# A change to a kernel

A Trainium2 kernel in Tile. Each change is traced through the code before it is run; then its result is given, and at the end why.

## The inputs

From the reference program:

~~~python
D_MODEL = 2048
BATCH = 1
SEQ = 256
DEPTH = 1
PLE_DIM = 256
MIX_WIDTH = D_MODEL
N_HEADS = 8
QK_NOPE_DIM = 128
QK_ROPE_DIM = 64
V_HEAD_DIM = 128
QK_HEAD_DIM = QK_NOPE_DIM + QK_ROPE_DIM
Q_LORA = 512
KV_LORA = 256
ATTN_WIDTH = N_HEADS * V_HEAD_DIM
ROPE_THETA = 10000.0
Q_BLOCK = 128
SSM_WIDTH = MIX_WIDTH - ATTN_WIDTH
SSM_GROUP = 16
SSM_GROUPS = SSM_WIDTH // SSM_GROUP
SSM_STATE = 64
DT_MIN = 1e-3
DT_MAX = 1e-1
N_IN = Q_LORA + KV_LORA + QK_ROPE_DIM + SSM_WIDTH
D_FF = int(math.ceil((8 * D_MODEL / 3) / 256) * 256)
EPS = 1e-6
kernel_name = "hybrid_mla_s5_parallel_heads"
_first_inputs = setup_inputs
_narrow_inputs = setup_inputs
~~~

The reference program's inputs, by name, type and shape:

~~~text
x: float32 [1, 256, 2048]
p: float32 [1, 1, 256, 256]
positions: int32 [1, 256]
g_mix_norm: float32 [1, 2048]
w_in: float32 [1, 2048, 1856]
g_q_lora: float32 [1, 512]
w_uq: float32 [1, 512, 1536]
g_kv_lora: float32 [1, 256]
w_ukv: float32 [1, 256, 2048]
g_q_head: float32 [1, 192]
g_k_head: float32 [1, 192]
lam_re: float32 [1, 64, 64]
lam_im: float32 [1, 64, 64]
log_dt: float32 [1, 64]
b_re: float32 [1, 64, 64, 16]
b_im: float32 [1, 64, 64, 16]
c_re: float32 [1, 64, 16, 64]
c_im: float32 [1, 64, 16, 64]
d_skip: float32 [1, 64, 16]
w_glu: float32 [1, 1024, 1024]
b_glu: float32 [1, 1024]
g_out_attn: float32 [1, 1024]
g_out_ssm: float32 [1, 1024]
w_o: float32 [1, 2048, 2048]
g_ffn_norm: float32 [1, 2048]
w_gate: float32 [1, 2048, 5632]
w_up: float32 [1, 2048, 5632]
w_down: float32 [1, 5632, 2048]
g_ple_norm: float32 [1, 2048]
w_ple_gate: float32 [1, 2048, 2048]
w_ple_proj: float32 [1, 256, 2048]
~~~

## The kernel

This version passes the check below. Parts that the changes do not touch are left out, as marked.

~~~python
import math
from collections import deque
from contextlib import ExitStack
import numpy as np
import concourse.bass as bass
import concourse.tile as tile
from concourse import mybir
from concourse._compat import with_exitstack
F32 = mybir.dt.float32
F32R = mybir.dt.float32r
I32 = mybir.dt.int32
AF = mybir.ActivationFunctionType
ALU = mybir.AluOpType
AX = mybir.AxisListType
D = 2048
TOK = 256
# ... lines 17 to 31 left out
C_MASK, C_MEXP, C_A8 = 0, 128, 384
N_C = 392
class Slots:
    def __init__(self, pool, tags):
        self.pool, self.free, self.own = pool, deque(tags), {}
    def try_get(self, shape, name, dtype=F32):
        if not self.free:
            return None
        tag = self.free.popleft()
        t = self.pool.tile(shape, dtype, tag=tag, name=name)
        self.own[id(t)] = (tag, t)
        return t
    def held(self):
        return [x[1].tensor.name for x in self.own.values()]
    def get(self, shape, name, dtype=F32):
        n = 0
        while True:
            t = self.try_get(shape, name, dtype)
            if t is not None:
                return t
            n += 1
            if n > 2000:
                raise RuntimeError(f"no slot for {name}: {self.held()}")
            yield None
    def get_n(self, n, shape, name, dtype=F32):
        k = 0
        while len(self.free) < n:
            k += 1
            if k > 2000:
                raise RuntimeError(f"no {n} slots for {name}: {self.held()}")
            yield None
        return [self.try_get(shape, name, dtype) for _ in range(n)]
    def put(self, *ts):
        for t in ts:
            tag, _ = self.own.pop(id(t))
            self.free.append(tag)
class Sched:
    SLACK = 2.5
    def __init__(self):
        self.tasks, self.flags = [], set()
        self.pe = self.dve = self.act = 0.0
    def add(self, gen, prio=1):
        if prio == 0:
            for v in gen:
                if v is None:
                    break
            else:
                return
        self.tasks.append([prio, gen])
        self.tasks.sort(key=lambda x: x[0])
    def room(self):
        return self.dve < self.pe + self.SLACK and self.act < self.pe + self.SLACK
    def step(self):
        self.dve = max(self.dve, self.pe - 3.0)
        self.act = max(self.act, self.pe - 3.0)
        for item in list(self.tasks):
            while item[0] == 0 or self.room():
                try:
                    v = next(item[1])
                except StopIteration:
                    self.tasks.remove(item)
                    break
                if v is None:
                    break
    def until(self, flag):
        n = 0
        while flag not in self.flags:
            self.step()
            self.pe += 1.0
            n += 1
            if n > 2000:
                raise RuntimeError(f"{flag} never comes")
class Weights:
    RAW, PART = 3, 4
# ... lines 106 to 112 stand in the diff
            ids.append(len(self.chunks))
            self.chunks.append((w, k, c0, n))
        return ids
    def load_to(self, i):
        while self.n_dma <= min(i, len(self.chunks) - 1):
            w, k, c0, n = self.chunks[self.n_dma]
            t = self.pool.tile([128, 2, n], F32, tag="raw", bufs=self.RAW, name="w_raw")
            self.nc.sync.dma_start(
                out=t, in_=w[k * 128:(k + 2) * 128, c0:c0 + n].rearrange("(k p) n -> p k n", p=128)
            )
            self.raw[self.n_dma] = t
            self.n_dma += 1
            for out, in_ in self.extra.pop(self.n_dma, ()):
                self.nc.sync.dma_start(out=out, in_=in_)
    def split_to(self, i):
        while self.n_split <= min(i, len(self.chunks) - 1):
# ... lines 129 to 134 stand in the diff
            self.nc.vector.tensor_tensor(out=lo, in0=raw, in1=hi.bitcast(F32), op=ALU.subtract)
            s = self.sched
            s.act += 2 * n * 0.83e-3 + 0.19
            s.dve = max(s.dve + 2 * n * 1.05e-3 + 0.06, s.act)
            self.part[self.n_split] = (hi, lo, s.dve)
            self.n_split += 1
    def take(self, i):
        self.split_to(i + self.PART - 1)
        self.load_to(i + self.PART - 1 + self.RAW)
        hi, lo, t = self.part.pop(i)
        self.sched.pe = max(self.sched.pe, t)
        return hi, lo
@with_exitstack
# ... lines 148 to 154 stand in the diff
    nc = tc.nc
    V, A, T = nc.vector, nc.scalar, nc.tensor
    big = ctx.enter_context(tc.tile_pool(name="big", bufs=1))
    wts = ctx.enter_context(tc.tile_pool(name="wts", bufs=1))
    con = ctx.enter_context(tc.tile_pool(name="con", bufs=1))
    sml = ctx.enter_context(tc.tile_pool(name="sml", bufs=2))
# ... lines 161 to 168 stand in the diff
    blk = {}
    blk["zq"] = W.block(w_in, 0, 16, 0, 512)
    blk["zkv"] = W.block(w_in, 0, 16, 512, 320)
    blk["uq"], blk["ukv"] = [], []
    for g in range(2):
# ... lines 174 to 187 stand in the diff
        while True:
            t = S.try_get(shape, name, dtype)
            if t is not None:
                return t
            sched.step()
            sched.pe += 1.0
            n += 1
            if n > 2000:
                raise RuntimeError(f"no slot for {name}: {S.held()}")
    def wait_n(n, shape, name, dtype=F32):
        return [wait_get(shape, name, dtype) for _ in range(n)]
    gc = con.tile([128, N_G], F32, name="gc")
    ident = con.tile([128, 128], F32, name="ident")
    id_r = con.tile([128, 128], F32R, name="id_r")
    mask_r = con.tile([128, 128], F32R, name="mask_r")
    ones = con.tile([128, 1], F32, name="ones")
    half_pi = con.tile([128, 1], F32, name="half_pi")
    gqk = con.tile([128, 1], F32, name="gqk")
    b_half = con.tile([128, 8], F32, name="b_half")
    g_os = con.tile([128, 8], F32, name="g_os")
    def stat(name, *dims):
        return con.tile([128, *dims], F32, name=name)
    rx, rx2, fq, fq2, fk, fk2 = (stat(n, 2) for n in ("rx", "rx2", "fq", "fq2", "fk", "fk2"))
    r_a, r_s, r_f, r_p = (stat(n, 2) for n in ("r_a", "r_s", "r_f", "r_p"))
    ss_z, ss_kv, ss_kr = (stat(n, 2) for n in ("ss_z", "ss_kv", "ss_kr"))
    ss_x = stat("ss_x", 2, 2)
    ss_f, ss_p = stat("ss_f", 4, 2), stat("ss_p", 4, 2)
    ss_qk = stat("ss_qk", 2, 2, NH)
    s_qk = stat("s_qk", 2, 2, NH)
    kr_s = stat("kr_s", 2, NH)
# ... lines 218 to 225 left out
        return any(a.tensor.name.startswith(("acc", "pp_")) for a in aps)
    def tt(o, a, b, op=ALU.mult):
        V.tensor_tensor(out=o, in0=a, in1=b, op=op)
        sched.dve += size(o) * 1.05e-3 + 0.1
    def ts(o, a, s1, s2=None, op0=ALU.mult, op1=ALU.add):
        V.tensor_scalar(out=o, in0=a, scalar1=s1, scalar2=s2, op0=op0, **({} if s2 is None else {"op1": op1}))
        sched.dve += size(o) * 0.55e-3 + 0.1
# ... lines 233 to 235 left out
    def act(o, i, f, **k):
        A.activation(out=o, in_=i, func=f, **k)
        sched.act += size(o) * 0.83e-3 + 0.19 + 0.09 * sum(n in k for n in ("accum_out",))
    def mm(o, a, b, start, stop):
        T.matmul(out=o, lhsT=a, rhs=b, start=start, stop=stop)
    def small(n):
        sched.pe += n
# ... lines 243 to 248 left out
        for _ in range(3):
# ... lines 250 to 252 left out
    def split(hi, lo, src, g=None):
        if g is None:
            act(hi, src, AF.Copy)
            tt(lo, src, hi.bitcast(F32), ALU.subtract)
        else:
            act(hi, src, AF.Copy, scale=g)
            stt(lo, src, g, hi.bitcast(F32), ALU.mult, ALU.subtract)
    def transpose(o, i, idt=None):
        T.transpose(out=o, in_=i, identity=ident if idt is None else idt)
        small(0.11)
    def chunk(cid, accs, lhs, first, last):
        w, k, c0, n = W.chunks[cid]
        wh, wl = W.take(cid)
        for kk in range(2):
# ... lines 267 to 273 left out
    def accs2():
        return [psa.tile([128, 512], F32, tag="acc", bufs=4, name="acc") for _ in range(2)]
    def block(ids, lhs, need=None):
        accs = accs2()
        for i, cid in enumerate(ids):
            if need is not None:
                need(W.chunks[cid][1])
            chunk(cid, accs, lhs, i == 0, i == len(ids) - 1)
        return accs
    def pp_get(name):
        return PP.get([128, 512], "pp_" + name)
    def quarter(pt, i):
        return pt[:, i * 128:i * 128 + 128]
    def splits(*items):
        for hi, lo, src, g in items:
            if g is None:
                act(hi, src, AF.Copy)
            else:
                act(hi, src, AF.Copy, scale=g)
        yield None
        for hi, lo, src, g in items:
            if g is None:
                tt(lo, src, hi.bitcast(F32), ALU.subtract)
            else:
                stt(lo, src, g, hi.bitcast(F32), ALU.mult, ALU.subtract)
    st = {}
    def s5_params():
# ... lines 301 to 345 left out
        act(cm, cm, AF.Sin, scale=-1.0, bias=half_pi)
# ... lines 347 to 380 left out
        dtab = dram.tile([2, 128, 128], F32, name="dtab")
        nc.gpsimd.dma_start(out=dtab.rearrange("r p n -> p r n"), in_=tab)
        yield None
        keep = yield from S.get([128, 3, 256], "keep")
        ta, tb, mg4 = (keep[:, i] for i in range(3))
        f4, f8 = lr[:, :32], lr[:, 32:64]
        kk = mg1
        ts(f4, rm[:, 224:256], INV_2PI)
        ts(f8, f4, 8.0, MAGIC, ALU.mult, ALU.add)
        ts(f8, f8, -MAGIC, None, ALU.add)
        stt(f8, f4, 8.0, f8, ALU.mult, ALU.subtract)
        V.tensor_copy(mg4[:, 0:32], mgm[:, 224:256])
        for f, t in ((f8, ta), (f4, tb)):
            t_ = t.rearrange("p (g a) -> p g a", a=8)
            tt(t_, f[:, :, None].to_broadcast([128, 32, 8]), a8c[:, None, :].to_broadcast([128, 32, 8]))
            ts(kk, t, MAGIC, -MAGIC, ALU.add, ALU.add)
            tt(t, t, kk, ALU.subtract)
        st["keep"] = keep
        yield 1
        bc = st["c2"]
        cr2, ci2 = (bc[:, i].rearrange("p (g h) -> p g h", h=16) for i in range(2))
        pw = [q[:, 128:256].rearrange("p (l g) -> p g l", l=4)[:, :, :, None] for q in (prr, pri)]
        et = yield from S.get([128, 1024], "et")
# ... lines 404 to 419 stand in the diff
            yield 1
            tt(f1, crb, ai)
            yield 1
            tt(f0, f0, e, ALU.subtract)
            yield 1
            tt(e, cib, ar)
            yield 1
            tt(f1, f1, e, ALU.add)
            yield 1
        st["F"] = ff
        bb = yield from S.get_n(2, [128, 32, 32], "bb")
        for b_ in bb:
            nc.gpsimd.memset(b_, 0.0)
        br2, bi2 = (st["b2"][:, i].rearrange("p (g h) -> p g h", h=16) for i in range(2))
        cb = [c[:, 128:160, None].to_broadcast([128, 32, 16]) for c in (cre, cim)]
        e0, e1 = (et[:, 512 * i:512 * i + 512].rearrange("p (g h) -> p g h", h=16) for i in range(2))
# ... lines 436 to 438 left out
        for s in range(2):
            p = slice(64 * s, 64 * s + 64)
            tt(bb[0][p, :, 16 * s:16 * s + 16], e0[p], e1[p], ALU.subtract)
# ... lines 442 to 445 left out
        for s in range(2):
            p = slice(64 * s, 64 * s + 64)
            stt(bb[1][p, :, 16 * s:16 * s + 16], e0[p], -1.0, e1[p], ALU.mult, ALU.subtract)
        yield 1
        S.put(st["b2"], bc, st["cs"], *ws)
        sched.flags.add("params")
        kp = yield from pp_get("k")
        for g in range(32):
            rho, i = g // 16, g % 16
            ih, i8 = i // 8, i % 8
# ... lines 456 to 462 stand in the diff
                yield 1
        yield None
        kv = kp.rearrange("p (i e) -> p i e", i=8)
        ks = yield from S.get([128, 8, 64], "ks")
        act(ks, kv, AF.Copy)
        yield None
        tt(ks[:, :, 0:16], ks[:, :, 0:16], ddt, ALU.add)
        PP.put(kp)
        nc.gpsimd.dma_start(out=kflat[:, :, 48:112], in_=ks)
        S.put(ks, pr, *bb)
        yield 1
        ee = []
        for ih in range(2):
            tre, tim, bre, bim, ere = yield from S.get_n(5, [128, 1024], "e")
            for i, t in enumerate((bre, bim)):
                nc.gpsimd.dma_start(out=t, in_=bE[:, i, ih * 1024:ih * 1024 + 1024])
            for i, t in enumerate((tre, tim)):
                src = bass.AP(tensor=dtab.tensor, offset=dtab.offset + i * 16384 + ih * 1024,
                              ap=[[2048, 8], [0, 16], [1, 1024]])
                nc.gpsimd.dma_start(out=t, in_=src)
# ... lines 483 to 487 left out
            tt(et, tim, bim)
# ... lines 489 to 491 left out
            tt(ere, ere, et, ALU.subtract)
# ... lines 493 to 498 left out
            ee.append((ere, tre))
        st["E"] = ee
        S.put(et)
        mt = yield from S.get_n(2, [128, 8, 2, 64], "mt")
        KS = 8 * 112
        for rho in range(2):
            for ih in range(2):
                for s in range(2):
# ... lines 507 to 513 stand in the diff
        while "keep" not in st:
            yield None
        ta, tb, mg4 = (st["keep"][:, i] for i in range(3))
        ta, tb = (t.rearrange("p (g a) -> p g a", a=8) for t in (ta, tb))
        rot = []
        for rho in range(2):
            g = slice(16 * rho, 16 * rho + 16)
            cf, sf, dc = yield from S.get_n(3, [128, 1024], "rot")
            d3 = dc.rearrange("p (g c) -> p g c", c=64)
            act(d3, mg4[:, 16 * rho:16 * rho + 16, None].to_broadcast([128, 16, 64]), AF.Copy)
            tt(sf.rearrange("p (g a b) -> p g a b", a=8, b=8), ta[:, g, :, None].to_broadcast([128, 16, 8, 8]),
               tb[:, g, None, :].to_broadcast([128, 16, 8, 8]), ALU.add)
            yield 1
            ts(cf, sf, MAGIC, -MAGIC, ALU.add, ALU.add)
# ... lines 528 to 533 left out
            rot.append((cf, sf, dc))
        yield None
        for cf, sf, dc in rot:
            act(cf, cf, AF.Sin, scale=-SIN_SCALE, bias=half_pi)
            yield 1
            act(sf, sf, AF.Sin, scale=SIN_SCALE)
# ... lines 540 to 584 stand in the diff
            for iq in range(4):
                pv = yield from pp_get("v")
                for i4 in range(4):
                    i = 4 * iq + i4
# ... lines 589 to 596 stand in the diff
                vr, vi = pv[:, 0:256], pv[:, 256:512]
                tt(wre[:, h], cf[:, h], vr)
                tt(tm[0][:, h], sf[:, h], vi)
                tt(wim[:, h], cf[:, h], vi)
                tt(tm[1][:, h], sf[:, h], vr)
                PP.put(pv)
                yield 1
            tt(wre, wre, tm[0], ALU.add)
            yield 1
            tt(wim, wim, tm[1], ALU.subtract)
# ... lines 607 to 629 stand in the diff
            for w in (wre, wim):
                V.tensor_tensor_scan(out=w, data0=dc, data1=w, initial=0.0, op0=ALU.mult, op1=ALU.add)
                sched.dve += 1.2
                yield 1
            sre = yield from S.get([128, 16, 64], "sre")
            sim = wre.rearrange("p (g c) -> p g c", c=64)
            V.memset(sre[:, :, 0:1], 0.0)
            wr_, wi_, c_, s_, t_ = (q.rearrange("p (g c) -> p g c", c=64)[:, :, 0:63] for q in (wre, wim, cf, sf, tm[0]))
            o0, o1 = sre[:, :, 1:64], sim[:, :, 1:64]
# ... lines 639 to 647 left out
            yield 1
            stt(o1, t_, -1.0, wi_, ALU.mult, ALU.subtract)
            V.memset(sim[:, :, 0:1], 0.0)
# ... lines 651 to 713 stand in the diff
        V.tensor_copy(pf, rt["pos"])
        for t in range(2):
            ts(ang[:, t], rt["invf"], pf[:, t:t + 1])
        ts(kq, ang, INV_2PI, MAGIC, ALU.mult, ALU.add)
        ts(kq, kq, -MAGIC, None, ALU.add)
        for c in (P1, P2, P3, P4):
            stt(ang, kq, -c, ang)
        ts(ang, ang, PI_F, -PI_F, ALU.min, ALU.max)
# ... lines 722 to 724 left out
        act(co, co, AF.Sin, scale=-1.0, bias=half_pi)
        yield None
        for i, (g, tab) in enumerate(((0, co), (1, sn), (1, co), (0, sn), (2, co), (3, sn), (3, co), (2, sn))):
            tt(rt["tab"][:, i], tab, rt["g"][:, g:g + 1, :].to_broadcast([128, 2, 32]))
        sched.flags.add("rope")
        yield 1
    def rope(o, v, base, nh):
        rt = st["rope"]
        tb = [rt["tab"][:, base + i, :, None, :].to_broadcast([128, 2, nh, 32]) for i in range(4)]
# ... lines 734 to 749 left out
    def z_task(name, n, nk, zh, zl, g0, acc, ssum, extra):
# ... lines 751 to 758 left out
        for i0 in range(0, nk, 2):
            pt = yield from pp_get("z")
# ... lines 761 to 818 left out
    def head_pair(b):
# ... lines 820 to 832 left out
        for j, x_ in enumerate((q, k)):
            pt = yield from pp_get("qk")
# ... lines 835 to 842 left out
        pt = yield from pp_get("qk")
# ... lines 844 to 855 left out
    def head(b, d, qT, kT, rT, left):
# ... lines 857 to 861 left out
        pp = yield from pp_get("at")
# ... lines 863 to 936 left out
    def norm_task(xt, cb, ss, hi, lo, g0, flag):
        for t in range(2):
            pt = yield from pp_get("n")
            act(pt, xt(t, cb), AF.Square, accum_out=ss[:, cb, t:t + 1])
            PP.put(pt)
        for i0 in range(0, 4, 2):
            pt = yield from pp_get("n")
            for i in range(2):
                for t in range(2):
                    transpose(quarter(pt, 2 * i + t), xt(t, cb)[:, (i0 + i) * 128:(i0 + i) * 128 + 128])
            yield None
            yield from splits(*((hi[cb][:, i0 + i], lo[cb][:, i0 + i], pt[:, i * 256:i * 256 + 256],
                                 gc[:, g0 + 4 * cb + i0 + i:g0 + 4 * cb + i0 + i + 1]) for i in range(2)))
            PP.put(pt)
        sched.flags.add(f"{flag}{cb}")
        yield 1
    def total_rstd(r, ss):
        v = sml.tile([128, 2], F32, tag="sv", name="sv")
# ... lines 955 to 958 left out
        ts(v, v, 1.0 / D, EPS, ALU.mult, ALU.add)
        rsqrt(r, v, 2)
    def tiles4(hi, lo, k0=0):
        def lhs(k, t):
            k -= k0
            s = slice(128 * t, 128 * t + 128)
# ... lines 965 to 968 left out
    act(b_half[:, 0:1], ones, AF.Copy)
    nc.sync.dma_start(out=gc, in_=gains)
# ... lines 971 to 973 left out
    for q in range(4):
        for h in range(2):
            nc.sync.dma_start(out=xr[q][:, 2 * h:2 * h + 2, :], in_=xT[:, 4 * q + 2 * h:4 * q + 2 * h + 2, :])
            if q == 0:
# ... lines 978 to 983 stand in the diff
    pr = wait_get([128, 896], "prm")
# ... lines 985 to 990 stand in the diff
                  "tmp": rs[:, 672:928]}
    wk_r = {n: rs[:, 672 + 64 * i:736 + 64 * i].rearrange("p (t d) -> p t d", t=2)
            for i, n in enumerate(("ang", "kq", "sn", "co"))}
    st["rope"].update(wk_r)
    st["rope"]["pos"] = rs[:, 928:930].bitcast(I32)
    st["rope"]["pf"] = rs[:, 930:932]
    nc.gpsimd.dma_start(out=st["rope"]["g"], in_=grope)
    nc.gpsimd.dma_start(out=st["rope"]["invf"], in_=ivf)
    nc.gpsimd.dma_start(out=st["rope"]["pos"], in_=pos)
    kr2 = con.tile([128, 2, 2, 64], F32, name="kr2")
    st["krraw"], st["rope"]["krr"] = kr2[:, 0], kr2[:, 1]
    xt_ = wait_n(2, [128, 2, 1024], "x_tok") if False else [wait_get([128, 1024], "x_tok") for _ in range(4)]
    b2t, c2t = wait_n(2, [128, 2, 512], "b2c2")
    st["b2"], st["c2"] = b2t, c2t
    W.extra[7] = [(c2t, c2)]
    W.extra[8] = [(b2t, b2)]
    for i in range(4):
        W.extra[9 + i] = [(xt_[i], x[128 * (i // 2):128 * (i // 2) + 128, 1024 * (i % 2):1024 * (i % 2) + 1024])]
    def h_half(q):
        for i in range(2):
            k = 2 * q + i
            a, b = k // 4, k % 4
            split(hh[a][:, b], hl[a][:, b], xr[a][:, b], gc[:, G_MIX + k:G_MIX + k + 1])
    h_half(0)
    def setup_task():
        act(id_r, ident, AF.Copy)
        act(mask_r, cs[:, C_MASK:C_MASK + 128], AF.Copy)
        tt(gqk, gc[:, G_QN:G_QN + 1], gc[:, G_KN:G_KN + 1])
        ts(b_half, gc[:, B_GLU:B_GLU + 8], 0.5)
        ts(g_os, gc[:, G_OS:G_OS + 8], 0.5)
        yield 1
    lhs_h = tiles4(hh, hl)
# ... lines 1023 to 1034 left out
    acc = block(blk["zq"], lhs_h, need_h)
    def x_stats():
# ... lines 1037 to 1045 left out
        ts(v, v, 1.0 / D, EPS, ALU.mult, ALU.add)
        rsqrt(rx, v, 2)
        tt(rx2, rx, rx)
        sched.flags.add("rx")
# ... lines 1050 to 1053 left out
    sched.add(z_task("zq", 512, 4, zqh, zql, G_QL, acc, ss_z, False), 0)
    sched.add(x_stats(), 1)
    acc = block(blk["zkv"], lhs_h)
    sched.add(z_task("zkv", 320, 2, zk[:, 0], zk[:, 1], G_KVL, acc, ss_kv, True), 0)
    sched.until("zq")
    sched.until("rx")
    sched.until("rope")
    lhs_q = lambda k, t: (zqh[:, k, 128 * t:128 * t + 128], zql[:, k, 128 * t:128 * t + 128])
    lhs_kv = lambda k, t: (zk[:, 0, k, 128 * t:128 * t + 128], zk[:, 1, k, 128 * t:128 * t + 128])
    sched.until("zkv")
    sched.add(latent_norms(), 0)
    st["o"] = ([], [])
    for g in range(2):
        for b in (2 * g, 2 * g + 1):
            qs.append(wait_get([128, 1024], "q_tok"))
            qkv_evac(b, block(blk["uq"][b], lhs_q), True)
        sched.until("fk")
        for b in (2 * g, 2 * g + 1):
            ks_.append(wait_get([128, 1024], "k_tok"))
            vs.append(wait_get([128, 2, 2, 256], "v", F32R))
            qkv_evac(b, block(blk["ukv"][b], lhs_kv), False)
        sched.add(head_norms(g), 0)
# ... lines 1076 to 1091 stand in the diff
    for t in range(2):
        for h in range(2):
            nc.gpsimd.dma_start(out=xs[t][h], in_=x[128 * t:128 * t + 128, 1024 * h:1024 * h + 1024])
    def xv(t, cb):
        return xs[t][cb // 2][:, 512 * (cb % 2):512 * (cb % 2) + 512]
    def residual(acc, r, cb):
        for t in range(2):
            stt(xv(t, cb), acc[t], r[:, t:t + 1], xv(t, cb))
    oh, ol = st["o"]
    lhs_o = tiles4(oh, ol)
    for b in range(4):
# ... lines 1103 to 1109 stand in the diff
    sl = wait_n(2, [128, 4, 256], "sl", F32R)
    def glu_out(b, acc):
        for c in range(4):
            act(sg[b][:, c], acc[c][:, 0:256], AF.Tanh, scale=0.5, bias=b_half[:, 4 * b + c:4 * b + c + 1])
        yield None
        for c in range(4):
            stt(yf[b][:, c], sg[b][:, c], 1.0, yf[b][:, c], ALU.add, ALU.mult)
        yield None
        yield from splits(*((sh[b][:, c], sl[b][:, c], yf[b][:, c], g_os[:, 4 * b + c:4 * b + c + 1])
                            for c in range(4)))
        act(sg[b], yf[b], AF.Square)
        sched.flags.add(f"s{b}")
        yield None
        if b == 1:
            S.put(*yf)
            yield None
            pp = yield from pp_get("cs")
            for t in range(2):
                for k in range(8):
                    mm(pp[:, t:t + 1], sg[k // 4][:, k % 4, 128 * t:128 * t + 128], ones, k == 0, k == 7)
            yield None
            v = sml.tile([128, 2], F32, tag="fv", name="fv")
            ts(v, pp[:, 0:2], 0.25 / 1024.0, EPS, ALU.mult, ALU.add)
            PP.put(pp)
            rsqrt(r_s, v, 2)
            S.put(*sg)
            sched.flags.add("os")
    for b in range(2):
        acc = accs2() + accs2()
# ... lines 1139 to 1144 stand in the diff
                ah, al = yh[yk[0]][:, yk[1]], yl[yk[0]][:, yk[1]]
                for c in range(4):
                    o = acc[c][:, 0:256]
                    cc = slice(128 * c, 128 * c + 128)
                    mm(o, wh[:, kk, cc], ah, i == 0 and kk == 0, False)
                    mm(o, wh[:, kk, cc], al, False, False)
                    mm(o, wl[:, kk, cc], ah, False, i == len(ids) - 1 and kk == 1)
                sched.pe += 1.3
                sched.step()
        sched.add(glu_out(b, acc), 0)
    S.put(*yh, *yl)
# ... lines 1156 to 1158 left out
    def need_s(k):
        sched.until(f"s{(k - 8) // 4}")
    for b in range(4):
        acc = block(blk["wos"][b], lhs_s, need_s)
        sched.until("os")
        residual(acc, r_s, b)
# ... lines 1165 to 1168 left out
    gh, gl = [], []
    def gate_task(b):
        h = yield from S.get([128, 4, 256], "gh", F32R)
        l = yield from S.get([128, 4, 256], "gl", F32R)
        gh.append(h)
        gl.append(l)
        f2 = lambda a: a.rearrange("p k n -> p (k n)")
        for i0 in range(0, 4, 2):
            pt = yield from pp_get("g")
            for i in range(2):
                for t in range(2):
                    transpose(quarter(pt, 2 * i + t), wsg[b % 2][:, t, (i0 + i) * 128:(i0 + i) * 128 + 128])
            yield None
            yield from splits((f2(h[:, i0:i0 + 2]), f2(l[:, i0:i0 + 2]), pt, None))
            PP.put(pt)
        sched.flags.add(f"g{b}")
    def need_f(k):
        sched.until(f"hf{(k + 1) // 4}")
    for b in range(11):
        acc = block(blk["gu"][b][0], lhs_f, need_f if b == 0 else None)
        if b == 0:
            total_rstd(r_f, ss_f)
        for t in range(2):
            act(wsg[b % 2][:, t], acc[t], AF.Silu, scale=r_f[:, t:t + 1])
        acc = block(blk["gu"][b][1], lhs_f)
        for t in range(2):
            tt(wsg[b % 2][:, t], acc[t], wsg[b % 2][:, t])
        sched.add(gate_task(b), 0)
    S.put(*fh, *fl)
    lhs_g = tiles4(gh, gl)
# ... lines 1199 to 1205 stand in the diff
        acc = block(blk["down"][b], lhs_g, need_g)
        residual(acc, r_f, b)
# ... lines 1208 to 1224 stand in the diff
    po = wait_n(2, [128, 2, 512], "po")
    for b in range(4):
        acc = block(blk["ple"][b], lhs_h2, need_p)
        if b == 0:
            total_rstd(r_p, ss_p)
# ... lines 1230 to 1243 stand in the diff
def _layout(inp):
    f = lambda n: np.asarray(inp[n])[0]
    a = {}
    xm = f("x")
    a["x"] = xm
    a["xT"] = xm.T.reshape(16, 128, TOK).transpose(1, 0, 2)
    a["pT"] = np.asarray(inp["p"])[0, 0].T.reshape(2, 128, TOK).transpose(1, 0, 2)
    a["pos"] = np.asarray(inp["positions"])[0].reshape(2, 128).T
    rows = [f(n).reshape(-1, 128) for n in ("g_mix_norm", "g_q_lora", "g_kv_lora", "g_out_attn", "g_out_ssm",
# ... lines 1253 to 1255 left out
    a["gains"] = np.concatenate(rows, 0).T
    gr = np.stack([gq[128:160], gq[160:192], gk[128:160], gk[160:192]])
    a["grope"] = np.broadcast_to(gr[None], (128, 4, 32))
    prm = []
    for n in ("lam_re", "lam_im", "log_dt"):
        v = f(n)
        if v.ndim == 1:
# ... lines 1263 to 1269 stand in the diff
    for n in ("b_re", "b_im"):
# ... lines 1271 to 1290 stand in the diff
def kernel(**inputs):
    import concourse.bacc as _bacc
    from concourse.bass_utils import run_bass_kernel_spmd as _run
    nc = _bacc.Bacc("TRN2", target_bir_lowering=False, num_devices=1)
    arrays, args = {}, []
    for name, v in _layout(inputs).items():
        v = np.ascontiguousarray(v)
        arrays[f"in_{name}_dram"] = v
        args.append(nc.dram_tensor(f"in_{name}_dram", v.shape, mybir.dt.from_np(v.dtype), kind="ExternalInput").ap())
    args.append(nc.dram_tensor("out_0_dram", (TOK, D), F32, kind="ExternalOutput").ap())
# ... lines 1301 to 1303 left out
    return r.results[0]["out_0_dram"].reshape(1, TOK, D)
~~~

## The check

Each version is built for the chip and then run in the instruction-level simulator with its race detector on. The run must end, and the outputs must be finite and agree with the reference within bounds. A version can fail by a data race, a semaphore race, a deadlock, NaN or inf, wrong values, a read of memory that it has not written, or a refusal by the build. The simulator fills memory that was never written with NaN and refuses most reads of bytes that still belong to an earlier tile. Tile gives a tile its slot at its first write; tiles of one tag take their slots in the order in which the code first writes them, while other ready work may be reordered; a deadlock over slots is found when the kernel is built. The race detector takes semaphore waits and drains, with what follows from them, as order. Queue order serves between TensorE's matmuls and transposes, except in the row-tile case below; on another engine it does not order a compute instruction's write after an earlier compute instruction's read, whatever the distance. It also counts as data races, when nothing orders them, two engines on one PSUM bank and 32-partition quadrant, reads included; two matmuls from different row tiles of one tiling mode into one bank and quadrant; and two Pool instructions in which different Q7 cores both read or both write the same 16 partitions, the cores being counted from each operand's start partition. A wait on an engine's compute instruction covers its earlier compute instructions. Most reads of SBUF or PSUM bytes last written under another tensor's name are refused, padding included.

## Change 1, to the kernel above

~~~diff
--- before.py
+++ after.py
@@ -106,7 +106,7 @@
     def __init__(self, nc, pool, sched):
         self.nc, self.pool, self.sched, self.chunks = nc, pool, sched, []
         self.raw, self.part, self.n_dma, self.n_split = {}, {}, 0, 0
-        self.extra = {}
+        self.extra, self.native = {}, set()
     def block(self, w, k0, nk, c0, n):
         ids = []
         for k in range(k0, k0 + nk, 2):
@@ -129,6 +129,10 @@
             self.load_to(self.n_split)
             n = self.chunks[self.n_split][3]
             raw = self.raw.pop(self.n_split)
+            if self.n_split in self.native:
+                self.part[self.n_split] = (raw, None, 0.0)
+                self.n_split += 1
+                continue
             hi = self.pool.tile([128, 2, n], F32R, tag="w_hi", bufs=self.PART, name="w_hi")
             lo = self.pool.tile([128, 2, n], F32R, tag="w_lo", bufs=self.PART, name="w_lo")
             self.nc.scalar.activation(out=hi, in_=raw, func=AF.Copy)
@@ -148,7 +152,7 @@
 def hybrid_layer_kernel(
     ctx: ExitStack,
     tc: tile.TileContext,
-    x, xT, pT, pos, gains, grope, prm, bE, b2, c2, dd, cst, eye, ivf,
+    x, xT, pT, pos, gains, grope, prm, bE, b2, c2, dd, cst, eye, ivf, sel,
     w_in, w_uq, w_ukv, w_glu, w_o, w_gate, w_up, w_down, w_ple_gate, w_ple_proj,
     out,
 ):
@@ -161,8 +165,7 @@
     psa = ctx.enter_context(tc.tile_pool(name="psa", bufs=1, space=bass.MemoryType.PSUM))
     psb = ctx.enter_context(tc.tile_pool(name="psb", bufs=1, space=bass.MemoryType.PSUM))
     dram = ctx.enter_context(tc.tile_pool(name="scratch", bufs=1, space=bass.MemoryType.DRAM))
-    S = Slots(big, [f"s{i}" for i in range(34)])
-    SF = Slots(big, [f"f{i}" for i in range(4)])
+    S = Slots(big, [f"s{i}" for i in range(39)])
     PP = Slots(psb, [f"pp{i}" for i in range(4)])
     sched = Sched()
     W = Weights(nc, wts, sched)
@@ -174,14 +177,15 @@
         blk["uq"] += [W.block(w_uq, 0, 4, 384 * b, 384) for b in (2 * g, 2 * g + 1)]
         blk["ukv"] += [W.block(w_ukv, 0, 2, 512 * b, 512) for b in (2 * g, 2 * g + 1)]
     blk["u"] = [W.block(w_in, 0, 16, 832 + 512 * b, 512) for b in range(2)]
+    blk["pp"] = [W.block(w_ple_proj, 0, 2, 512 * b, 512) for b in range(4)]
+    W.native.update(i for b in blk["pp"] for i in b)
     blk["woa"] = [W.block(w_o, 0, 8, 512 * b, 512) for b in range(4)]
-    blk["glu"] = [W.block(w_glu, 0, 8, 512 * b, 512) for b in range(2)]
+    blk["glu"] = [[W.block(w_glu, k, 2, 512 * b, 512)[0] for k in (0, 2, 4, 6)] for b in range(2)]
     blk["wos"] = [W.block(w_o, 8, 8, 512 * b, 512) for b in range(4)]
     blk["gu"] = []
     for b in range(11):
         blk["gu"].append((W.block(w_gate, 0, 16, 512 * b, 512), W.block(w_up, 0, 16, 512 * b, 512)))
     blk["down"] = [W.block(w_down, 0, 44, 512 * b, 512) for b in range(4)]
-    blk["pp"] = [W.block(w_ple_proj, 0, 2, 512 * b, 512) for b in range(4)]
     blk["ple"] = [W.block(w_ple_gate, 0, 16, 512 * b, 512) for b in range(4)]
     def wait_get(shape, name, dtype=F32):
         n = 0
@@ -404,16 +408,16 @@
         ff = []
         for rho in range(2):
             g = slice(16 * rho, 16 * rho + 16)
-            fre = yield from SF.get([128, 16, 80], "fre")
-            fim = yield from SF.get([128, 16, 80], "fim")
+            fre = yield from S.get([128, 16, 64], "fre")
+            fim = yield from S.get([128, 16, 64], "fim")
             ff.append((fre, fim))
             act(fre[:, :, 0:16], cr2[:, g], AF.Copy)
             act(fim[:, :, 0:16], ci2[:, g], AF.Copy)
-            shp = [128, 16, 4, 16]
+            shp = [128, 16, 3, 16]
             crb, cib = (c[:, g, None, :].to_broadcast(shp) for c in (cr2, ci2))
-            ar, ai = (q[:, g].to_broadcast(shp) for q in pw)
-            f0, f1 = (f[:, :, 16:80].rearrange("p g (l h) -> p g l h", l=4) for f in (fre, fim))
-            e = et.rearrange("p (g l h) -> p g l h", g=16, l=4)
+            ar, ai = (q[:, g, 0:3].to_broadcast(shp) for q in pw)
+            f0, f1 = (f[:, :, 16:64].rearrange("p g (l h) -> p g l h", l=3) for f in (fre, fim))
+            e = et[:, 0:768].rearrange("p (g l h) -> p g l h", g=16, l=3)
             tt(f0, crb, ar)
             yield 1
             tt(e, cib, ai)
@@ -456,7 +460,7 @@
             q = ih * 2 + rho
             o = kp[32 * q:32 * q + 32, i8 * 64:i8 * 64 + 64]
             for r in range(2):
-                T.matmul(out=o, lhsT=bb[r][:, g], rhs=ff[rho][r][:, i, 0:64], start=(r == 0), stop=(r == 1),
+                T.matmul(out=o, lhsT=bb[r][:, g], rhs=ff[rho][r][:, i, :], start=(r == 0), stop=(r == 1),
                          tile_position=(0, 32 * q))
             small(0.12)
             if g % 8 == 7:
@@ -507,7 +511,7 @@
                     off = ((ih * 2 + rho) * 2 + s) * 16 * KS
                     src = bass.AP(tensor=kpad.tensor, offset=kpad.offset + off,
                                   ap=[[16, 4], [KS, 16], [112, 8], [1, 64]])
-                    nc.gpsimd.dma_start(out=mt[ih][64 * rho:64 * rho + 64, :, s, :], in_=src)
+                    nc.gpsimd.dma_start(out=mt[ih][64 * s:64 * s + 64, :, rho, :], in_=src)
         st["M"] = mt
         yield 1
     def rot_tables():
@@ -540,45 +544,40 @@
             yield 1
         S.put(st["keep"])
         st["rot"] = rot
-    def s5_main(ut):
-        um = yield from S.get_n(2, [128, 16, 64], "um")
-        for s in range(2):
-            uq2 = []
-            for r in range(2):
-                uc = yield from S.get([64, 4, 256], "uc")
-                c0 = s * 512 + r * 256
-                for t in range(2):
-                    for j in range(4):
-                        nc.gpsimd.dma_start(out=uc[32 * t:32 * t + 32, 3 - j, :], in_=ut[t][j::4, c0:c0 + 256])
-                uq2.append(uc)
-            ud = yield from S.get_n(2, [64, 8, 2, 64], "ud")
-            yield None
-            yield None
-            for r in range(2):
-                for ih in range(2):
-                    o = ud[ih][:, :, r].rearrange("c i (j h) -> c i j h", j=4)
-                    i_ = uq2[r][:, :, 128 * ih:128 * ih + 128].rearrange("c j (i h) -> c i j h", h=16)
-                    act(o, i_, AF.Copy)
-                yield 1
-            S.put(*uq2)
-            for ih in range(2):
-                pt = yield from pp_get("u")
+    def u_task(s, acc):
+        if s == 0:
+            for t in range(2):
+                ts(rxm[:, t], st["mk"], rx[:, t:t + 1])
+        while "um" not in st:
+            st["um"] = yield from S.get_n(2, [128, 16, 64], "um")
+        um = st["um"]
+        for ih in range(2):
+            pt = yield from pp_get("u")
+            for t in range(2):
+                v = yield from S.get([128, 8, 2, 4, 16], "uv")
+                i_ = acc[t].rearrange("p (r q i h) -> p q r i h", r=2, q=2, h=16)[:, ih]
+                for j in range(4):
+                    act(v[:, :, :, 3 - j, :].rearrange("p i r h -> p r i h"), i_, AF.Copy, scale=rxm[:, t, j:j + 1])
+                yield None
                 for i in range(8):
-                    transpose(pt[:, i * 64:i * 64 + 64], ud[ih][:, i].rearrange("c r e -> c (r e)"), ident[:64, :64])
-                yield None
-                act(um[s][:, 8 * ih:8 * ih + 8].rearrange("p i c -> p (i c)"), pt, AF.Copy)
-                PP.put(pt)
-            S.put(*ud)
-            yield 1
-        S.put(*ut)
+                    mm(pt[:, i * 64 + 32 * t:i * 64 + 32 * t + 32], v[:, i].rearrange("p r j h -> p (r j h)"),
+                       st["sel"], True, True)
+                small(0.6)
+                S.put(v)
+            yield None
+            act(um[s][:, 8 * ih:8 * ih + 8].rearrange("p i c -> p (i c)"), pt, AF.Copy)
+            PP.put(pt)
+        sched.flags.add(f"um{s}")
+    def s5_main():
+        while "um1" not in sched.flags:
+            yield None
+        um = st["um"]
         while "rot" not in st or "M" not in st:
             yield None
         mt, ee, ff, rot = st["M"], st["E"], st["F"], st["rot"]
-        sv, yms = [], []
         wv = []
         tm = yield from S.get_n(2, [128, 1024], "tm")
         for rho in range(2):
-            pr_ = slice(64 * rho, 64 * rho + 64)
             cf, sf, dc = rot[rho]
             wre, wim = yield from S.get_n(2, [128, 1024], "w")
             wv.append((wre, wim))
@@ -589,8 +588,10 @@
                     for s in range(2):
                         for r in range(2):
                             T.matmul(out=pv[64 * s:64 * s + 64, r * 256 + i4 * 64:r * 256 + i4 * 64 + 64],
-                                     lhsT=ee[i // 8][r][pr_, (i % 8) * 128 + s * 64:(i % 8) * 128 + s * 64 + 64],
-                                     rhs=um[s][pr_, i, :], start=True, stop=True, tile_position=(64 * rho, 64 * s))
+                                     lhsT=ee[i // 8][r][64 * s:64 * s + 64,
+                                                        (i % 8) * 128 + rho * 64:(i % 8) * 128 + rho * 64 + 64],
+                                     rhs=um[rho][64 * s:64 * s + 64, i, :], start=True, stop=True,
+                                     tile_position=(64 * s, 64 * s))
                 small(1.0)
                 yield None
                 h = slice(256 * iq, 256 * iq + 256)
@@ -607,23 +608,7 @@
             yield 1
         for e in ee:
             S.put(*e)
-        for rho in range(2):
-            pr_ = slice(64 * rho, 64 * rho + 64)
-            ym = yield from S.get([128, 16, 64], "ym")
-            yms.append(ym)
-            for ih in range(2):
-                pm = yield from pp_get("m")
-                for i8 in range(8):
-                    for s in range(2):
-                        T.matmul(out=pm[64 * s:64 * s + 64, i8 * 64:i8 * 64 + 64], lhsT=um[s][pr_, 8 * ih + i8, :],
-                                 rhs=mt[ih][pr_, i8, s, :], start=True, stop=True, tile_position=(64 * rho, 64 * s))
-                small(1.0)
-                yield None
-                act(ym[:, 8 * ih:8 * ih + 8].rearrange("p i e -> p (i e)"), pm, AF.Copy)
-                PP.put(pm)
-                yield 1
-        S.put(*um, *mt)
-        yt = []
+        y3 = [[], [], []]
         for rho in range(2):
             cf, sf, dc = rot[rho]
             wre, wim = wv[rho]
@@ -651,63 +636,43 @@
             yield 1
             S.put(wim, cf, sf, dc)
             fre, fim = ff[rho]
-            ym = yms[rho]
+            if rho == 0:
+                for lst, n, d in zip(y3, ("yf", "yh", "yl"), (F32, F32R, F32R)):
+                    lst += yield from S.get_n(2, [128, 4, 256], n, d)
             for ih in range(2):
                 pf = yield from pp_get("y")
                 for i8 in range(8):
                     i = 8 * ih + i8
                     for s in range(2):
                         p = slice(64 * s, 64 * s + 64)
+                        o = pf[p, i8 * 64:i8 * 64 + 64]
+                        T.matmul(out=o, lhsT=um[rho][p, i, :], rhs=mt[ih][p, i8, rho, :], start=True, stop=False,
+                                 tile_position=(64 * s, 64 * s))
                         for r, (a, f) in enumerate(((sre, fre), (sim, fim))):
-                            T.matmul(out=pf[p, i8 * 64:i8 * 64 + 64], lhsT=a[p, i, :], rhs=f[p, i, 16:80],
-                                     start=(r == 0), stop=(r == 1), tile_position=(64 * s, 64 * s))
-                small(2.0)
+                            T.matmul(out=o, lhsT=a[p, i, :], rhs=f[p, i, :], start=False, stop=(r == 1),
+                                     tile_position=(64 * s, 64 * s))
+                small(3.0)
                 yield None
-                yv = ym[:, 8 * ih:8 * ih + 8].rearrange("p i e -> p (i e)")
-                tt(yv, pf, yv, ALU.add)
+                yg = yield from S.get([128, 4, 128], "yg")
+                act(yg.rearrange("p l (i h) -> p i l h", h=16), pf.rearrange("p (i l h) -> p i l h", i=8, l=4),
+                    AF.Gelu_apprx_tanh)
                 PP.put(pf)
-            S.put(sre, wre)
-            SF.put(fre, fim)
-            yg = yield from S.get([128, 4, 16, 16], "yg")
-            yield None
-            act(yg.rearrange("p l g h -> p g l h"), ym.rearrange("p g (l h) -> p g l h", l=4), AF.Gelu_apprx_tanh)
-            S.put(ym)
-            if not yt:
-                yt += yield from S.get_n(2, [128, 1024], "yt")
-            for s in range(2):
-                for t in range(2):
-                    p0 = 64 * s + 32 * t
-                    c0 = s * 512 + rho * 256
-                    nc.gpsimd.dma_start(out=yt[t][:, c0:c0 + 256],
-                                        in_=yg.rearrange("p l g h -> p l (g h)")[p0:p0 + 32])
-            S.put(yg)
-            yield 1
-        S.put(*tm)
-        while SF.free:
-            S.free.append(SF.free.popleft())
-        yield None
-        yield None
-        y3 = [[], [], []]
-        for q in range(2):
-            yf = yield from S.get([128, 4, 256], "yf")
-            yh = yield from S.get([128, 4, 256], "yh", F32R)
-            yl = yield from S.get([128, 4, 256], "yl", F32R)
-            for kh in range(2):
+                yield None
                 pt = yield from pp_get("yt")
-                for k in range(2):
-                    for t in range(2):
-                        c0 = (4 * q + 2 * kh + k) * 128
-                        transpose(quarter(pt, 2 * k + t), yt[t][:, c0:c0 + 128])
+                for l in range(4):
+                    transpose(quarter(pt, l), yg[:, l])
                 yield None
-                act(yf[:, 2 * kh:2 * kh + 2].rearrange("p k n -> p (k n)"), pt, AF.Copy)
+                for s in range(2):
+                    act(y3[0][rho][:, 2 * s + ih].rearrange("p (c l) -> p c l", l=4),
+                        pt.rearrange("p (l s c) -> p s c l", l=4, s=2)[:, s], AF.Copy)
                 PP.put(pt)
-            yield from splits((yh, yl, yf, None))
-            for a, b in zip(y3, (yf, yh, yl)):
-                a.append(b)
-            yield 1
-        S.put(*yt)
-        st["y"] = y3
-        sched.flags.add("y")
+                S.put(yg)
+            S.put(sre, wre, fre, fim)
+            yield from splits((y3[1][rho], y3[2][rho], y3[0][rho], None))
+            st["y"] = y3
+            sched.flags.add(f"y{rho}")
+            yield 1
+        S.put(*tm, *um, *mt)
     def rope_prep():
         rt = st["rope"]
         pf, ang, kq, sn, co = rt["pf"], rt["ang"], rt["kq"], rt["sn"], rt["co"]
@@ -978,6 +943,10 @@
                 W.load_to(h)
         W.load_to(min(q + 1, 3))
     nc.gpsimd.dma_start(out=ident, in_=eye)
+    rxm = stat("rxm", 2, 4)
+    ms = con.tile([128, 36], F32, name="ms")
+    nc.gpsimd.dma_start(out=ms, in_=sel)
+    st["sel"], st["mk"] = ms[:, 0:32], ms[:, 32:36]
     cs = wait_get([128, N_C], "cs")
     st["cs"] = cs
     nc.gpsimd.dma_start(out=cs, in_=cst)
@@ -985,6 +954,8 @@
     st["prm"] = pr
     nc.gpsimd.dma_start(out=pr[:, 0:768], in_=prm.rearrange("p a b -> p (a b)"))
     nc.gpsimd.dma_start(out=pr[:, 768:896], in_=dd.rearrange("p a b -> p (a b)"))
+    pr32 = wait_get([128, 2, 256], "pr32")
+    nc.gpsimd.dma_start(out=pr32, in_=pT)
     rs = wait_get([128, 1024], "rope")
     st["rope"] = {"tab": rs[:, 0:512].rearrange("p (i t d) -> p i t d", i=8, t=2),
                   "g": rs[:, 512:640].rearrange("p (g d) -> p g d", g=4), "invf": rs[:, 640:672],
@@ -1076,16 +1047,27 @@
         for b in (2 * g, 2 * g + 1):
             sched.add(head_pair(b), 1)
     S.put(zqh, zql, zk)
-    ut = None
     for b in range(2):
-        acc = block(blk["u"][b], lhs_h)
-        if b == 0:
-            ut = wait_n(2, [128, 1024], "ut")
-        for t in range(2):
-            act(ut[t][:, 512 * b:512 * b + 512], acc[t], AF.Copy, scale=rx[:, t:t + 1])
+        sched.add(u_task(b, block(blk["u"][b], lhs_h)), 0)
     S.put(*hh, *hl)
     sched.add(rot_tables(), 2)
-    sched.add(s5_main(ut), 1)
+    sched.add(s5_main(), 1)
+    pjd = dram.tile([4, 2, 128, 512], F32, name="pjd")
+    for b in range(4):
+        acc = accs2()
+        w, k, c0, n = W.chunks[blk["pp"][b][0]]
+        raw = W.take(blk["pp"][b][0])[0]
+        for kk in range(2):
+            for t in range(2):
+                mm(acc[t], pr32[:, kk, 128 * t:128 * t + 128], raw[:, kk], kk == 0, kk == 1)
+            sched.pe += 1.75
+            sched.step()
+        pj = wait_get([128, 2, 512], "pj")
+        for t in range(2):
+            act(pj[:, t], acc[t], AF.Copy)
+            nc.gpsimd.dma_start(out=pjd[b, t], in_=pj[:, t])
+        S.put(pj)
+    S.put(pr32)
     sched.until("oa")
     S.put(rs)
     xs = [wait_n(2, [128, 1024], "xs") for _ in range(2)]
@@ -1103,7 +1085,7 @@
         acc = block(blk["woa"][b], lhs_o)
         residual(acc, r_a, b)
     S.put(*oh, *ol)
-    sched.until("y")
+    sched.until("y0")
     yf, yh, yl = st["y"]
     sg = wait_n(2, [128, 4, 256], "sg")
     sh = wait_n(2, [128, 4, 256], "sh", F32R)
@@ -1139,6 +1121,8 @@
         ids = blk["glu"][b]
         for i, cid in enumerate(ids):
             w, k, c0, n = W.chunks[cid]
+            if i == 2:
+                sched.until("y1")
             wh, wl = W.take(cid)
             for kk in range(2):
                 yk = (k + kk) // 4, (k + kk) % 4
@@ -1199,7 +1183,6 @@
     def need_g(k):
         sched.until(f"g{k // 4}")
     ph, pl = [], []
-    pr32 = None
     for b in range(4):
         ph.append(wait_get([128, 4, 256], "ph", F32R))
         pl.append(wait_get([128, 4, 256], "pl", F32R))
@@ -1208,17 +1191,10 @@
         sched.add(norm_task(xv, b, ss_p, ph, pl, G_PLE, "hp"), 0)
         if b == 0:
             S.put(*wsg)
-            pr32 = wait_get([128, 2, 256], "pr32")
-            nc.gpsimd.dma_start(out=pr32, in_=pT)
-    pq = wait_get([128, 2, 2, 256], "pq", F32R)
-    split(pq[:, 0], pq[:, 1], pr32)
-    S.put(*gh, *gl, pr32)
-    pj = [wait_n(4, [128, 512], "pj") for _ in range(2)]
-    lhs_p = lambda k, t: (pq[:, 0, k, 128 * t:128 * t + 128], pq[:, 1, k, 128 * t:128 * t + 128])
-    for b in range(4):
-        acc = block(blk["pp"][b], lhs_p)
-        for t in range(2):
-            act(pj[t][b], acc[t], AF.Copy)
+            pj = wait_n(4, [128, 2, 512], "pj")
+            for c in range(4):
+                nc.gpsimd.dma_start(out=pj[c], in_=pjd[c].rearrange("t p n -> p t n"))
+    S.put(*gh, *gl)
     lhs_h2 = tiles4(ph, pl)
     def need_p(k):
         sched.until(f"hp{(k + 1) // 4}")
@@ -1230,14 +1206,14 @@
         for t in range(2):
             o = po[b % 2][:, t]
             act(o, acc[t], AF.Sigmoid, scale=r_p[:, t:t + 1])
-            tt(o, o, pj[t][b])
+            tt(o, o, pj[b][:, t])
             tt(o, o, xv(t, b), ALU.add)
             nc.sync.dma_start(out=out[128 * t:128 * t + 128, 512 * b:512 * b + 512], in_=o)
 def _constants():
     c = np.zeros((128, N_C), np.float32)
     q = np.arange(128)
     c[:, C_MASK:C_MASK + 128] = np.where(q[None, :] <= q[:, None], 0.0, -1e30)
-    c[:, C_MEXP:C_MEXP + 128] = ((q // 16) % 4)[:, None]
+    c[:, C_MEXP:C_MEXP + 128] = ((q // 16) % 4 + 1)[:, None]
     c[:, C_MEXP + 128:C_MEXP + 256] = np.repeat(np.arange(1, 5), 32)[None, :]
     c[:, C_A8:C_A8 + 8] = np.arange(8)[None, :]
     return c
@@ -1263,7 +1239,7 @@
             v = np.broadcast_to(v[:, None], (64, 64))
         v = v.reshape(2, 2, 16, 64)
         e = np.broadcast_to(v.transpose(1, 2, 0, 3)[:, None], (2, 4, 16, 2, 64)).reshape(128, 128)
-        s = v.transpose(0, 3, 1, 2).reshape(128, 1, 32)
+        s = v.transpose(1, 3, 0, 2).reshape(128, 1, 32)
         prm.append(np.concatenate([e, np.broadcast_to(s, (128, 4, 32)).reshape(128, 128)], 1))
     a["prm"] = np.stack(prm, 1)
     be, b2 = [], []
@@ -1271,20 +1247,22 @@
         v = f(n).reshape(2, 2, 16, 64, 16)
         e = v.transpose(1, 4, 2, 0, 3)[:, None]
         be.append(np.broadcast_to(e, (2, 4, 16, 16, 2, 64)).reshape(128, 2048))
-        b2.append(v.transpose(0, 3, 1, 2, 4).reshape(128, 512))
+        b2.append(v.transpose(1, 3, 0, 2, 4).reshape(128, 512))
     a["bE"] = np.stack(be, 1)
     a["b2"] = np.stack(b2, 1)
-    a["c2"] = np.stack([f(n).reshape(2, 2, 16, 16, 64).transpose(0, 4, 1, 2, 3).reshape(128, 512)
+    a["c2"] = np.stack([f(n).reshape(2, 2, 16, 16, 64).transpose(1, 4, 0, 2, 3).reshape(128, 512)
                         for n in ("c_re", "c_im")], 1)
     dsk = f("d_skip").reshape(2, 2, 2, 8, 16)
     dd = np.zeros((2, 2, 2, 16, 8, 16), np.float32)
     for h in range(16):
-        dd[:, :, :, h, :, h] = dsk.transpose(2, 1, 0, 3, 4)[:, :, :, :, h]
+        dd[:, :, :, h, :, h] = dsk.transpose(2, 0, 1, 3, 4)[:, :, :, :, h]
     a["dd"] = dd.reshape(128, 8, 16)
     a["cst"] = _constants()
     a["eye"] = np.eye(128, dtype=np.float32)
     inv = 1.0 / (np.float32(10000.0) ** (np.arange(0, 64, 2, dtype=np.float32) / np.float32(64.0)))
     a["ivf"] = np.broadcast_to(inv.astype(np.float32)[None], (128, 32))
+    q = np.arange(128)
+    a["sel"] = np.concatenate([q[:, None] // 4 == np.arange(32), q[:, None] % 4 == np.arange(4)], 1).astype(np.float32)
     for n in ("w_in", "w_uq", "w_ukv", "w_glu", "w_o", "w_gate", "w_up", "w_down", "w_ple_gate", "w_ple_proj"):
         a[n] = f(n)
     return a
~~~

### Trace

1. Hunks in order.
 - `Weights`: `native` set; a native chunk stays in its `raw` slot and has no `w_hi`/`w_lo`.
 - Signature: `sel`.
 - Pools: `SF` (4 tags) goes, `S` grows from 34 to 39.
 - Chunk order: `pp` moves to after `u` and is native; `glu` is one id per k.
 - F tiles: [128,16,64], powers 0..3; the kernel matmul reads all 64 columns.
 - `mt`: s and rho swap places.
 - `u_task` replaces the DMA shuffle of u; `s5_main` accumulates um·M and state·F in one PSUM group, then gelu, transpose and splits per rho.
 - Setup: `rxm`, `ms`, early `pr32`.
 - `pp` block early, spilled to DRAM tile `pjd`, read back during down.
 - `glu` waits for `y0`, then `y1`.
 - Layouts: `C_MEXP` +1, transposes for `prm`, `b2`, `c2`, `dd`, new `sel`.

2. Space. Four f slots were 16·80·4 = 5120 B each, 20480 B in all. Five S slots of 4096 B make 20480 B. New constants are `rxm` (32 B) and `ms` (144 B, about 160 padded). The largest new S tiles, `uv`, `pj` and `fre`, have 1024 floats and fit a slot. Growth is about 192 B.

3. Arguments. `_layout` puts `sel` after `ivf` and before `w_in`, as the signature does. `ms` is [128,36] and the array is 32+4 columns wide; both views lie inside bytes that the DMA wrote.

4. `u_task` values. `mk[q,j]` is 1 where q%4 == j, so `rxm[:, t, j]` is rx there and 0 elsewhere. v position 3-j holds the token rows with remainder j. The matmul with `sel` (q//4 == c) gives out[(r,j',h), c] = u[4c+3-j']. Columns are i·64+32t+c: first i=0,t=0 → 0..31; middle i=4,t=1 → 288..319; last i=7,t=1 → 480..511. All 512 are written before the `act` into `um`. In v, j = 0..3 covers positions 3..0, so nothing is left unwritten. The view `(r q i h)` has 2·2·8·16 = 512 columns. Every output is a complete matmul, so clearing bits costs nothing.

5. Do rho and s agree after the swap? A group is (a0,a1,i), channel 512·a0+256·a1. `um[b]` has b = a0 and partition half r = a1. The E tile has partition (a1,j,h), column (i8,a0,n); the new lhsT takes partitions 64s and column rho·64, so s = a1, rho = a0. `prm`'s s part, `b2` and `c2` now put a1 on partitions and a0 on columns. `dd` becomes (ih,a0,a1), matching the kp rows (ih,rho,s). `mt` takes the same offset but lands at partition 64s, index rho, as the matmul reads it. These agree.

6. Does the power shift balance? E uses `C_MEXP` first columns, now m+1, so the state carries one more factor of lambda. F for the output was columns 16:80, powers 1..4; now 0..3. The product is the same, and the scan is linear. The convolution table used powers 0..3 and still does; `pw` cut to 0:3 still comes from columns 1..4. How E's coefficient is formed is in left-out lines; the printed lines balance.

7. PSUM groups in y. For each (i8,s): start with um·mt, then sre·fre, then sim·fim with stop, all on `tile_position=(64*s, 64*s)`. s=0 writes partitions 0-63, s=1 writes 64-127, so different row tiles never share a quadrant. In one quadrant the group of i8=0 is complete before i8=1 starts, in queue order; the start then clears bits only, as the Trainium skill says of `first_mm`, and finished sums stay. Operand partitions are 64s on both sides.

8. After gelu. `yg` [128,4,128] is written over all i, h, l. Transpose l gives pt[(i h), l·128+(s c)]; s=0 and s=1 write blocks 2s+ih of `y3[0][rho]`, token 4c+l. After ih=0,1, blocks 0,2,1,3 are written before `splits` reads. Channel = 512rho+256s+128ih+16i+h, consistent with `yk` = (k//4, k%4). Gelu reads PSUM on ScalarE, which is allowed.

9. Flags. `glu` takes yh[0] for k = 0..3 (i = 0,1) after `y0`; at i=2 it waits for `y1` before k=4. Flag `y{rho}` comes after that rho's splits. All six y tiles exist when rho=0 is done, so `st["y"]` unpacks fully.

10. Native weights and the raw slots. With RAW = 3, chunks n0..n0+3 are native. The DMA of n0+3 waits for the matmul on n0. `take(n0+1)` emits the ScalarE copy of n0+4, whose DMA waits for the matmul on n0+1. Does that matmul wait for later ScalarE work? Its acc slots may be those of `u_task(1)`, whose last reads are emitted around its fourth step, while pp0 gives only two. So those acts follow the n0+4 copy in code. Neither those acts nor their v slots need n0+4 or pp1's result: the `pj` put back by then is pp0's. Tile may move such ready acts ahead, so no true cycle appears.

11. Can `u_task(0)` stall for slots so long that both tasks enter `get_n(2)` and overwrite `st["um"]`? It has priority 0 and the steps of an eight-chunk block to finish, needing six. Slot use by the left-out attention lines cannot be totalled; this stays a residual risk.

12. Slot peak in down: gh+gl 22, xs 4, ph+pl 8, pj 4 = 38 of 39; `wsg` is put before `pj` is taken. Just after `y0`, at most: xs 4, y 6, um 2, mt 2, tm 2, rot 3, w 2, F 2, sre and yg 2, plus sg/sh/sl 6 = 31. Both fit. `um`, `mt` and `tm` are put after the last use.

13. `pjd` is a Tile DRAM tile, written by DMA from `pj` and later read by `pjd[c].rearrange("t p n -> p t n")`; Tile tracks the write-then-read, and all 4·2 blocks are written. The plain F32 product with `pr32` replaces a split product, and take order u, pp, woa matches chunk ids.

14. Weighing: indices, layouts, power shift and groups close. The riskiest new access is the acc slot that `u_task(1)` and pp1 may share; it closes because the `A.activation` reads of acc depend on nothing after pp1. Remaining doubt is slot pressure in unseen code, where a deadlock would be met first. The forecast is a pass.

Verdict before the run: it passes the check (chance of passing: 68 in 100).

### Result

The version passed the check.

## Why change 1 passed

A near version failed with a data race:

~~~text
PsumBankConflict: PSUM bank conflict (core 0): PE WRITE(pp_y_2628) and the earlier PE WRITE(pp_y_2628) both use PSUM bank 7, partitions 64-95, and nothing orders them: the earlier instruction is PE instruction #1225 and engine PE is only synchronized with PE instructions through #1182. PSUM collision: two Tensor Engine matmuls from different row tiles (stationary operands at SBUF partitions 0 and 64, tiling mode 64x64) write the same PSUM bank quadrant (partitions 64-127 and 64-127) without ordering. The PE array runs different row tiles of one tiling mode concurrently; on trn2 this is NRT error 1004 (PSUM_COLLISION) at 4 or more fp32 columns per matmul and silently wrong sums at 1-2 columns [cut]
~~~

From that version to this one (the hunks that bear on the fault; one other is left out):

~~~diff
--- before.py
+++ after.py
@@ -512,5 +512,5 @@
                     src = bass.AP(tensor=kpad.tensor, offset=kpad.offset + off,
                                   ap=[[16, 4], [KS, 16], [112, 8], [1, 64]])
-                    nc.gpsimd.dma_start(out=mt[ih][64 * rho:64 * rho + 64, :, s, :], in_=src)
+                    nc.gpsimd.dma_start(out=mt[ih][64 * s:64 * s + 64, :, rho, :], in_=src)
         st["M"] = mt
         yield 1
@@ -579,5 +579,4 @@
         tm = yield from S.get_n(2, [128, 1024], "tm")
         for rho in range(2):
-            pr_ = slice(64 * rho, 64 * rho + 64)
             cf, sf, dc = rot[rho]
             wre, wim = yield from S.get_n(2, [128, 1024], "w")
@@ -590,6 +589,8 @@
                         for r in range(2):
                             T.matmul(out=pv[64 * s:64 * s + 64, r * 256 + i4 * 64:r * 256 + i4 * 64 + 64],
-                                     lhsT=ee[i // 8][r][pr_, (i % 8) * 128 + s * 64:(i % 8) * 128 + s * 64 + 64],
-                                     rhs=um[s][pr_, i, :], start=True, stop=True, tile_position=(64 * rho, 64 * s))
+                                     lhsT=ee[i // 8][r][64 * s:64 * s + 64,
+                                                        (i % 8) * 128 + rho * 64:(i % 8) * 128 + rho * 64 + 64],
+                                     rhs=um[rho][64 * s:64 * s + 64, i, :], start=True, stop=True,
+                                     tile_position=(64 * s, 64 * s))
                 small(1.0)
                 yield None
@@ -639,5 +640,4 @@
                 for lst, n, d in zip(y3, ("yf", "yh", "yl"), (F32, F32R, F32R)):
                     lst += yield from S.get_n(2, [128, 4, 256], n, d)
-            pr_ = slice(64 * rho, 64 * rho + 64)
             for ih in range(2):
                 pf = yield from pp_get("y")
@@ -647,6 +647,6 @@
                         p = slice(64 * s, 64 * s + 64)
                         o = pf[p, i8 * 64:i8 * 64 + 64]
-                        T.matmul(out=o, lhsT=um[s][pr_, i, :], rhs=mt[ih][pr_, i8, s, :], start=True, stop=False,
-                                 tile_position=(64 * rho, 64 * s))
+                        T.matmul(out=o, lhsT=um[rho][p, i, :], rhs=mt[ih][p, i8, rho, :], start=True, stop=False,
+                                 tile_position=(64 * s, 64 * s))
                         for r, (a, f) in enumerate(((sre, fre), (sim, fim))):
                             T.matmul(out=o, lhsT=a[p, i, :], rhs=f[p, i, :], start=False, stop=(r == 1),
@@ -663,13 +663,11 @@
                     transpose(quarter(pt, l), yg[:, l])
                 yield None
-                k = 2 * rho + ih
                 for s in range(2):
-                    act(y3[0][s][:, k].rearrange("p (c l) -> p c l", l=4),
+                    act(y3[0][rho][:, 2 * s + ih].rearrange("p (c l) -> p c l", l=4),
                         pt.rearrange("p (l s c) -> p s c l", l=4, s=2)[:, s], AF.Copy)
                 PP.put(pt)
                 S.put(yg)
             S.put(sre, wre, fre, fim)
-            k = slice(2 * rho, 2 * rho + 2)
-            yield from splits(*((y3[1][s][:, k], y3[2][s][:, k], y3[0][s][:, k], None) for s in range(2)))
+            yield from splits((y3[1][rho], y3[2][rho], y3[0][rho], None))
             st["y"] = y3
             sched.flags.add(f"y{rho}")
@@ -1242,5 +1240,5 @@
         v = v.reshape(2, 2, 16, 64)
         e = np.broadcast_to(v.transpose(1, 2, 0, 3)[:, None], (2, 4, 16, 2, 64)).reshape(128, 128)
-        s = v.transpose(0, 3, 1, 2).reshape(128, 1, 32)
+        s = v.transpose(1, 3, 0, 2).reshape(128, 1, 32)
         prm.append(np.concatenate([e, np.broadcast_to(s, (128, 4, 32)).reshape(128, 128)], 1))
     a["prm"] = np.stack(prm, 1)
@@ -1250,13 +1248,13 @@
         e = v.transpose(1, 4, 2, 0, 3)[:, None]
         be.append(np.broadcast_to(e, (2, 4, 16, 16, 2, 64)).reshape(128, 2048))
-        b2.append(v.transpose(0, 3, 1, 2, 4).reshape(128, 512))
+        b2.append(v.transpose(1, 3, 0, 2, 4).reshape(128, 512))
     a["bE"] = np.stack(be, 1)
     a["b2"] = np.stack(b2, 1)
-    a["c2"] = np.stack([f(n).reshape(2, 2, 16, 16, 64).transpose(0, 4, 1, 2, 3).reshape(128, 512)
+    a["c2"] = np.stack([f(n).reshape(2, 2, 16, 16, 64).transpose(1, 4, 0, 2, 3).reshape(128, 512)
                         for n in ("c_re", "c_im")], 1)
     dsk = f("d_skip").reshape(2, 2, 2, 8, 16)
     dd = np.zeros((2, 2, 2, 16, 8, 16), np.float32)
     for h in range(16):
-        dd[:, :, :, h, :, h] = dsk.transpose(2, 1, 0, 3, 4)[:, :, :, :, h]
+        dd[:, :, :, h, :, h] = dsk.transpose(2, 0, 1, 3, 4)[:, :, :, :, h]
     a["dd"] = dd.reshape(128, 8, 16)
     a["cst"] = _constants()
~~~

The easiest place to break is the new three-matmul group in the `"y"` loop: um·mt opens it with `start=True, stop=False`, and sre·fre and sim·fim add to the same `o`. Here they do: `rhs=mt[ih][p, i8, rho, :]` and `lhsT=um[rho][p, i, :]` start at partition 64s, as `a[p, i, :]` and `f[p, i, :]` do, and every one has `tile_position=(64 * s, 64 * s)`. Partitions 64s to 64s+63 are then written from row tile 64s alone, and queue order serves.

The near version wrote the first matmul from `um[s][pr_, i, :]` with `tile_position=(64 * rho, 64 * s)`. With rho=0, s=1 its operands start at partition 0 while the two state matmuls start at 64, and all write partitions 64-127 of one `pp_y` bank. That is the message's pair: row tiles 0 and 64, `pp_y_2628`, partitions 64-127 on both sides.

The message and the skill page both state the rule: different row tiles of one tiling mode must not write one bank and quadrant unordered. Making the row half equal s meant swapping the roles of the two group bits in `mt`, `um`, the E slice, `prm`, `b2`, `c2` and `dd`; the passing values show that these agree.

On a chip. No chip run of this version is shown, and a pass in the simulator leaves that open.

The trace in hindsight. The forecast was right. Step 7 decided it: s=0 and s=1 use distinct quadrants, and each quadrant one row tile; step 5 showed the layouts follow.

Step 12's "38 of 39" is right as a peak. gh and gl hold 11 each (22), xs 4, `pj` 4, and ph and pl grow by one pair per b: at the `pj` request, b=0, only 2 are held, so 32; the sum reaches 38 when b=3 takes its pair. At "31", the listed parts (4+6+2+2+2+3+2+2+2+6) do sum to 31.

Steps 6 and 11 leaned on left-out lines, for E's coefficient and for attention's slots; step 10 argued the raw-slot cycle from assumed reordering. The pass settles these for this build: values agree and no deadlock occurred.

To carry over. When matmuls of one tiling mode from separate loops are merged into one PSUM accumulation group, check that all of them have the same row tile (operand start partition and first entry of `tile_position`) for each bank and quadrant, or are ordered by a wait or a drain, and that every host layout follows the swap.
